# A change to a kernel

A Trainium2 kernel in raw Bass. Each change is traced through the code before it is run; then its result is given, and at the end why.

## The inputs

From the reference program:

~~~python
D_MODEL = 2048
BATCH = 1
SEQ = 256
DEPTH = 1
DEC_BATCH = 8
DEC_SEQ = 4
PAST_LEN = 256
PAGE_SIZE = 128
HEAD_DIM = 128
N_HEADS_TOTAL = D_MODEL // HEAD_DIM
N_HEADS_B = N_HEADS_TOTAL // 2
N_GROUPS_A = N_HEADS_TOTAL - N_HEADS_B
W_B = N_HEADS_B * HEAD_DIM
W_A = N_GROUPS_A * HEAD_DIM
D_MIX = W_A + W_B
CHUNK = 128
MOBA_BLOCK = 256
MOBA_TOPK = 3
MOBA_GATHER_ROWS = 64
NUM_BUCKETS = 32
MAX_DISTANCE = 1024
CONV_W = 3
D_FF = ((8 * D_MODEL // 3 + 127) // 128) * 128
ALPHA = (2 * DEPTH) ** 0.25
BETA = (8 * DEPTH) ** -0.25
LN_EPS = 1e-5
NEG_INF = -1e30
kernel_name = 'hymba_gmlp_moba_convffn_decoder_step'
_drawn_inputs = setup_inputs
def setup_inputs(seed: int = 0) -> dict:
    key = jax.random.key(seed)
    ks = jax.random.split(key, 32)
    f32 = jnp.float32
    n_pages = PAST_LEN // PAGE_SIZE
    n_used = DEC_BATCH * n_pages
    n_phys = n_used + max(1, n_used // 4)
    def nrm(k, shape, s):
        return jax.random.normal(k, shape, f32) * s
    page_table = jax.random.permutation(ks[0], n_phys)[:n_used].reshape(DEC_BATCH, n_pages).astype(jnp.int32)
    return {
        'x_prompt': nrm(ks[1], (BATCH, SEQ, D_MODEL), 1.0),
        'x_sample': nrm(ks[2], (DEC_BATCH, DEC_SEQ, D_MODEL), 1.0),
        'cache_k': nrm(ks[3], (DEPTH, n_phys, PAGE_SIZE, N_HEADS_B, HEAD_DIM), 1.0),
        'cache_v': nrm(ks[4], (DEPTH, n_phys, PAGE_SIZE, N_HEADS_B, HEAD_DIM), 1.0),
        'state_ffn_conv': nrm(ks[5], (DEPTH, DEC_BATCH, CONV_W - 1, 2 * D_FF), 1.0),
        'page_table': page_table,
        'c_prompt': nrm(ks[6], (BATCH, D_MODEL), 1.0),
        'c_sample': nrm(ks[7], (DEC_BATCH, D_MODEL), 1.0),
        'w_ada': nrm(ks[8], (DEPTH, D_MODEL, 6 * D_MODEL), 0.5 * D_MODEL ** -0.5),
        'b_ada': nrm(ks[9], (DEPTH, 6 * D_MODEL), 0.02),
        'w_in': nrm(ks[10], (DEPTH, D_MODEL, 3 * W_B + 2 * W_A), D_MODEL ** -0.5),
        'ln_sgu_g': 1.0 + nrm(ks[11], (DEPTH, W_A), 0.1),
        'ln_sgu_b': nrm(ks[12], (DEPTH, W_A), 0.02),
        'w_s': nrm(ks[13], (DEPTH, N_GROUPS_A, CHUNK, CHUNK), CHUNK ** -0.5),
        'b_s': 1.0 + nrm(ks[14], (DEPTH, N_GROUPS_A, CHUNK), 0.1),
        'rel_bias': nrm(ks[15], (NUM_BUCKETS, N_HEADS_B), 0.5),
        'norm_a_g': 1.0 + nrm(ks[16], (DEPTH, W_A), 0.1),
        'norm_b_g': 1.0 + nrm(ks[17], (DEPTH, W_B), 0.1),
        'w_out': nrm(ks[18], (DEPTH, D_MIX, D_MODEL), BETA * D_MIX ** -0.5),
        'ln1_g': 1.0 + nrm(ks[19], (DEPTH, D_MODEL), 0.1),
        'ln1_b': nrm(ks[20], (DEPTH, D_MODEL), 0.02),
        'w_up': nrm(ks[21], (DEPTH, D_MODEL, 2 * D_FF), D_MODEL ** -0.5),
        'w_conv': nrm(ks[22], (DEPTH, CONV_W, 2 * D_FF), CONV_W ** -0.5),
        'b_conv': nrm(ks[23], (DEPTH, 2 * D_FF), 0.02),
        'w_down': nrm(ks[24], (DEPTH, D_FF, D_MODEL), BETA * D_FF ** -0.5),
        'ln2_g': 1.0 + nrm(ks[25], (DEPTH, D_MODEL), 0.1),
        'ln2_b': nrm(ks[26], (DEPTH, D_MODEL), 0.02),
    }
def setup_inputs(seed=0):
    import zlib
    import numpy as np
    out = dict(_drawn_inputs(seed))
    spreads = {}
    factors = {'ln_sgu_b': 2.905,
     'b_s': 6.115,
     'norm_a_g': 5.522,
     'norm_b_g': 5.584,
     'ln1_b': 2.878,
     'b_conv': 8.0,
     'ln2_b': 2.907}
    for name, (base, spread) in spreads.items():
        noise = np.random.default_rng([zlib.crc32(name.encode()), seed]).standard_normal(out[name].shape)
        drawn = base * np.exp(spread * noise) if base else spread * noise
        out[name] = __import__('jax').numpy.asarray(drawn.astype(out[name].dtype))
    for name, factor in factors.items():
        out[name] = (out[name] * factor).astype(out[name].dtype)
    return out
~~~

## The kernel

This version passes the check below. Parts that the changes do not touch are left out, as marked.

~~~python
import math
from contextlib import ExitStack
import concourse.bass as bass
import numpy as np
from concourse import mybir
F32 = mybir.dt.float32
F32R = mybir.dt.float32r
I32 = mybir.dt.int32
ALU = mybir.AluOpType
ACT = mybir.ActivationFunctionType
AX = mybir.AxisListType
P = 128
D = 2048
SEQ = 256
NSEQ, TOK = 8, 4
SAMP = NSEQ * TOK
ROWS = SEQ + SAMP
HEADS = 8
# ... lines 19 to 21 left out
KT = D // P
FT = FF // P
BUCKETS, MAXDIST = 32, 1024
# ... lines 25 to 31 left out
OUT_BANKS = (2, 3)
SPREAD_BANKS = ((4, 5), (0, 1))
MODS = 9
SLAB = 2 * 4 * P
# ... lines 36 to 48 stand in the diff
S_UP = [S_OUT + 32, S_OUT + 128, S_OUT + 224]
S_DN = [S_UP[0] + 64, S_UP[1] + 64, S_UP[2] + 44]
def slab_columns(s):
    q = s - S_DN[2]
# ... lines 53 to 59 stand in the diff
GROUPS_BEFORE = [0, 8, 16]
ADA_STEPS = 16
# ... lines 62 to 84 stand in the diff
V_SG = V_CONV + 4 * 2 * FT
V_SB = V_SG + HEADS
V_ALL = V_SB + HEADS
# ... lines 88 to 91 left out
def buckets(n):
    nf = np.maximum(n, 1).astype(np.float32)
    half = BUCKETS // 2
# ... lines 95 to 113 left out
class Steps:
    def __init__(self, eng, sem):
        self.eng, self.sem, self.n, self.it, self.per, self.start = eng, sem, 0, None, 0, 0
    def link(self, ins):
        self.n += 1
        ins.then_inc(self.sem, 1)
        self.eng.wait_ge(self.sem, self.n if self.it is None else self.it * self.per + self.n)
    def enter(self, it, per):
        self.it, self.per, self.start = it, per, self.n
# ... lines 123 to 125 left out
        self.it = None
def decoder_layer_program(nc, io, n_phys):
    with ExitStack() as ctx:
        base = (nc.sbuf_base + 31) // 32 * 32
        ctx.enter_context(nc.sbuf_tensor("arena", [P, SBUF_BYTES // 4], F32))
# ... lines 131 to 139 left out
        T = KT * ROWS
        xT, _ = place("xT", [P, T])
        hH, o_h = place("hH", [P, T], F32R)
        hL, o_hl = place("hL", [P, T], F32R)
        modT, _ = place("modT", [P, 96 * MODS])
        vec, _ = place("vec", [P, V_ALL])
        cst, _ = place("cst", [P, C_ALL])
        ones, _ = place("ones", [P, P])
        cT, _ = place("cT", [P, KT * 32])
        raw, _ = place("raw", [P, RING * SLAB])
        wH, _ = place("wH", [P, RING * SLAB], F32R)
        wL, _ = place("wL", [P, RING * SLAB], F32R)
        ada, _ = place("ada", [P, RING * 1024])
        adaS, _ = place("adaS", [P, 512])
# ... lines 154 to 156 left out
        small, _ = place("small", [P, 160])
        cw, _ = place("cw", [P, 16])
        pages, _ = place("pages", [1, 16], I32)
        S4, o_s4 = place("S4", [P, 4 * ROWS])
        region = top
        proj, o_proj = place("proj", [P, 40 * ROWS])
# ... lines 163 to 166 left out
        mix, _ = place("mix", [P, 32 * ROWS], F32R, over=o_proj)
        adaX, _ = place("adaX", [P, 2 * 1024], over=o_h + 4 * H_SLOTS * ROWS)
        adaY, _ = place("adaY", [P, 2 * 1024], over=o_hl + 4 * H_SLOTS * ROWS)
        H32, _ = place("H32", [P, 4 * ROWS], over=o_v)
        hot, _ = place("hot", [BUCKETS + 1, REL_N], over=o_vn)
        rbias, _ = place("rbias", [BUCKETS + 1, HEADS], over=o_vn + 1568)
        bvec, _ = place("bvec", [HEADS, 2 * REL_N], over=o_vn + 1632)
        RRb, _ = place("RRb", [P, ROWS], over=o_vas)
        RRa, _ = place("RRa", [P, SEQ], over=o_hl + 17408)
        RRd, _ = place("RRd", [P, SAMP], over=o_h + 4384)
        VA0, _ = place("VA0", [P, 1024], over=o_h)
        VA1, _ = place("VA1", [P, 1024], over=o_hl)
        Lp, _ = place("Lp", [P, 2 * 384], over=o_va)
        Pp, _ = place("Pp", [P, 2 * 384], over=o_va + 3072)
        PTp, _ = place("PTp", [P, 2 * 384], over=o_va + 6144)
        BS, _ = place("BS", [P, 1024], over=o_vn)
        SG, _ = place("SG", [SAMP, 1024], over=o_s4)
        SH, _ = place("SH", [SAMP, 1024], over=o_past)
        SBi, _ = place("SBi", [P, 2 * ROWS], over=o_h)
        E4, _ = place("E4", [P, 2 * TOK], over=o_h + 2304)
        Qm, _ = place("Qm", [P, 2 * 256], over=o_h + 2336)
        Ls, _ = place("Ls", [P, 2 * ROWS], over=o_h + 4608)
        PTs, _ = place("PTs", [P, 4 * P], over=o_h + 6912)
        TB, _ = place("TB", [P, HEADS * 256], over=o_h + 9216)
        PN, _ = place("PN", [SAMP, 2 * P], over=o_h + 17408)
        KV0, _ = place("KV0", [P, 2048], over=o_hl + 9216)
        KV1, _ = place("KV1", [P, 2048], over=o_hl)
        KV2, _ = place("KV2", [P, 2048], over=o_h + 9216)
        PTm, _ = place("PTm", [P, 2 * 512], over=o_ws)
        OS, _ = place("OS", [P, 2 * P], over=o_bd)
# ... lines 197 to 199 left out
        U, _ = place("U", [P, 4 * UW])
        CV, o_cv = place("CV", [P, 4 * CW])
        SA, o_sa = place("SA", [P, 2 * CW])
        Ff, _ = place("Ff", [P, 2 * ROWS])
        E, _ = place("E", [P, 2 * FT * 18])
        WN, _ = place("WN", [P, 12 * ROWS], over=o_h)
        last_rows = [place(f"LR{r}", [n, 512], over=o_hl + 2048 * r)[0] for r, n in enumerate((P, P, SAMP))]
        H2, _ = place("H2", [P, 4 * ROWS], over=o_sa)
        adaF, _ = place("adaF", [P, 2 * 1024], over=o_ffH + 4 * 8 * ROWS)
        adaG, _ = place("adaG", [P, 2 * 1024], over=o_ffL + 4 * 8 * ROWS)
        ps = ctx.enter_context(nc.psum_tensor("ps", [P, 8, 512], F32))
        bias_rows = nc.dram_tensor("bias_rows", [2 * HEADS, REL_N], F32, kind="Internal").ap()
        ident = cst[:, C_ID:C_ID + P]
        KV3, _ = place("KV3", [P, 2048], over=o_v)
        KV = (KV0, KV1, KV2, KV3)
        def sem(name):
            return ctx.enter_context(nc.semaphore(name))
        raw_in = [sem(f"raw_in{i}") for i in range(RING)]
        ada_in = [sem(f"ada_in{i}") for i in range(ADA_RING)]
        hi_done = sem("hi_done")
        split_done = sem("split_done")
        used = sem("used")
        tile_done = sem("tile_done")
        ada_used = sem("ada_used")
        bank_full = [sem(f"bank_full{i}") for i in range(8)]
        bank_free = [sem(f"bank_free{i}") for i in range(8)]
        dve_step = sem("dve_step")
        small_in, rest_in, bias_in, gate_in, past_in = sem("small_in"), sem("rest_in"), sem("bias_in"), sem("gate_in"), sem("past_in")
        x_in, x_rest_in, c_in = sem("x_in"), sem("x_rest_in"), sem("c_in")
# ... lines 229 to 234 stand in the diff
        sgu_in, table_in = sem("sgu_in"), sem("table_in")
        var_ready, va_sd, va_rs, va_ready, gm_ready = sem("var_ready"), sem("va_sd"), sem("va_rs"), sem("va_ready"), sem("gm_ready")
        vas_done = sem("vas_done")
        logit_ready, exp_ready, prob_ready = sem("logit_ready"), sem("exp_ready"), sem("prob_ready")
        kv_in, kv_used = [sem("kv_in0"), sem("kv_in1"), sem("kv_in2"), sem("kv_in3")], sem("kv_used")
        qm_ready, ptm_ready, pages_in, tails_stored = sem("qm_ready"), sem("ptm_ready"), sem("pages_in"), sem("tails_stored")
        s_logit, s_exp, s_prob = sem("s_logit"), sem("s_exp"), sem("s_prob")
        sq_part, sq_ready, m_ready, mH_ready, m_split = (
            sem("sq_part"), sem("sq_ready"), sem("m_ready"), sem("mH_ready"), sem("m_split"))
        s4_ready, s4_copied = sem("s4_ready"), sem("s4_copied")
        ln_var, ln_sd, ln_root, mean_ready = sem("ln_var"), sem("ln_sd"), sem("ln_root"), sem("mean_ready")
        xn_ready, x1_ready, w_ready, y_ready, y_last = sem("xn_ready"), sem("x1_ready"), sem("w_ready"), sem("y_ready"), sem("y_last")
        h2_prompt, h2_32, h2H, h2_ready = sem("h2_prompt"), sem("h2_32"), sem("h2H"), sem("h2_ready")
        pads_set, past_ready, tails_ready = sem("pads_set"), sem("past_ready"), sem("tails_ready")
        conv_ready, silu_ready, ff32_ready, ffH_ready, ff_ready = (
            sem("conv_ready"), sem("silu_ready"), sem("ff32_ready"), sem("ffH_ready"), sem("ff_ready"))
        k_stored, v_stored, va_stored, stored = sem("k_stored"), sem("v_stored"), sem("va_stored"), sem("stored")
        taken, done = [1] * 5 + [0] * 3, [0] * 8
        JOBS = {}
        def take(pe, job, bank, it=0, per=0):
            if taken[bank]:
                pe.wait_ge(bank_free[bank], taken[bank] + it * per)
            JOBS[job] = (bank, done[bank], taken[bank], per)
            taken[bank] += 1
            return ps[:, bank, :]
# ... lines 260 to 262 left out
        def filled(eng, job, it=0):
            bank, n, _, per = JOBS[job]
            eng.wait_ge(bank_full[bank], n + 1 + it * per)
            return ps[:, bank, :]
        def release(ins, job):
            ins.then_inc(bank_free[JOBS[job][0]], 1)
        def released(eng, job, it=0):
            bank, _, n, per = JOBS[job]
            eng.wait_ge(bank_free[bank], n + 1 + it * per)
        def tile(t, k, lo=0, hi=ROWS):
            return t[:, k * ROWS + lo:k * ROWS + hi]
        def tiles(t, k, n, lo=0, hi=ROWS):
            if isinstance(k, int):
                v = t[:, k * ROWS:(k + n) * ROWS]
            else:
                v = t[:, bass.ds(k * ROWS, n * ROWS)]
            return v.rearrange("p (k c) -> p k c", k=n)[:, :, lo:hi]
        def spread(ap, *dims):
            return bass.AP(ap.tensor, ap.offset, [list(ap.ap[0])] + [list(d) for d in dims])
        def mods(k, n):
            if isinstance(k, int):
                v = modT[:, k * MODS:(k + n) * MODS]
            else:
                v = modT[:, bass.ds(k * MODS, n * MODS)]
            return (spread(v, [MODS, n], [0, SEQ]),
                    spread(v.rearrange("p (k c) -> p k c", k=n)[:, :, 1:MODS], [MODS, n], [1, NSEQ], [0, TOK]))
        def by_seq(v, n):
            return v.rearrange("p k (n t) -> p k n t", t=TOK)
        def ada_slot(slot, up=False):
            t = (ada, ada, ada, ada, adaF, adaF, adaG, adaG)[slot] if up else (ada, ada, ada, ada, adaX, adaX, adaY, adaY)[slot]
            o = (slot % 4 if slot < 4 else slot % 2) * 1024
            return t[:, o:o + 1024]
        def mix_hi(k):
            return tile(mix, 16 + k if k < 8 else k)
        def mix_lo(k):
            return tile(mix, 24 + k if k < 8 else k - 8)
        def mixed(k):
# ... lines 300 to 305 stand in the diff
        def root_at(a, lo):
            return (RRd[:, :] if lo else RRa[:, :]) if a == 0 else RRb[:, lo:SEQ if lo == 0 else ROWS]
        block = ctx.enter_context(nc.Block())
# ... lines 309 to 315 stand in the diff
                    w = (i % RING) * SLAB + (kk * n + t) * P
                    start, stop = first and kk == 0, last and kk == ktiles - 1
                    if start:
                        taking(t)
                    if arriving is not None and t == 0:
                        arriving(kk)
                    if between is not None:
                        between(t, kk)
                    out = ps[:, banks[t], 0:ROWS]
                    nc.tensor.matmul(out, wH[:, w:w + P], rhs_lo(kk), start=start, stop=False)
                    nc.tensor.matmul(out, wL[:, w:w + P], rhs_hi(kk), start=False, stop=False)
                    mm = nc.tensor.matmul(out, wH[:, w:w + P], rhs_hi(kk), start=False, stop=stop)
                    if kk == ktiles - 1 and t == n - 1:
                        mm.then_inc(used, 1)
                    elif stop:
                        mm.then_inc(tile_done, 1)
            def ada_slab(slot, turn, k, copies, bank=6, up=False):
                if k == 0:
                    pe.wait_ge(adaS_ready, copies)
                pe.wait_ge(ada_in[slot], turn * 16 + 16)
                src = ada_slot(slot, up)
# ... lines 337 to 339 left out
                mm.then_inc(ada_used, 1)
            def ada_half_slab(slot, turn, j, copies, bank):
                if j == 0 and copies:
                    pe.wait_ge(adaS_ready, copies)
                pe.wait_ge(ada_in[slot], turn * 16 + 16)
                src = ada_slot(slot)
                for kk in range(2):
                    k = 2 * j + kk
                    for c in range(4):
# ... lines 349 to 367 stand in the diff
                pe.wait_ge(adaS_ready, copies + 1)
                b = take(pe, job, bank, it, per)
                for j in range(blocks):
                    mm = nc.tensor.transpose(b[:, j * P:(j + 1) * P], adaS[:, j * P:(j + 1) * P], ident)
                fill(mm, job)
# ... lines 373 to 417 left out
            def joined_sums(job, parts_job, bank, parts, lo, hi):
                released(pe, parts_job)
                b = take(pe, job, bank)
                fill(nc.tensor.matmul(b[:, lo:hi], ones[:, :], parts, start=True, stop=True), job)
            def keep_busy(b, n):
# ... lines 423 to 450 stand in the diff
                if i == 51:
                    gate_rows(1)
# ... lines 453 to 691 left out
            for ph in range(3):
# ... lines 693 to 714 left out
                else:
                    for g in range(4):
                        for j in range(6):
                            if g == 0:
                                pe.wait_ge(ff_ready, GROUPS_BEFORE[2] + j + 1)
                            if g < 3:
                                products(S_DN[2] + 6 * g + j, 6 * g + j, lambda kk: tile(ffH, 2 * j + kk),
                                         lambda kk: tile(ffL, 2 * j + kk), range(4), j == 0, j == 5, ktiles=2 if j < 5 else 1,
                                         taking=lambda t: take(pe, ("down", 2, g, t), t))
                            else:
                                part, k = 2 * (j // 3), 4 * (j % 3)
                                products(S_DN[2] + 18 + j, 18 + j, lambda kk: tile(ffH, k + kk), lambda kk: tile(ffL, k + kk), (part, part + 1),
                                         j % 3 == 0, j % 3 == 2, ktiles=4 if j % 3 < 2 else 3,
                                         taking=lambda t: take(pe, ("down", 2, 3, part + t), part + t))
# ... lines 729 to 739 left out
        def _(sp):
            def load(s, source, index, slot, cols=SLAB):
                if not isinstance(s, int) or s >= RING:
                    sp.wait_ge(split_done, s - RING + 1)
                src = source[bass.ds(index, 1), :, :].rearrange("a p c -> (a p) c") if not isinstance(index, int) else source[index, :, :]
                sp.dma_start(raw[:, slot * SLAB:slot * SLAB + cols], src).then_inc(raw_in[slot], 16)
            def load_ada(a, slot):
                up = not isinstance(a, int)
                if up or a >= ADA_RING:
# ... lines 749 to 764 stand in the diff
                    sp.wait_ge(kv_used, 2 * NSEQ)
                for a in range(issued, limit):
                    load_ada(a, a % ADA_RING)
                issued = max(issued, limit)
# ... lines 769 to 777 left out
            with sp.Fori(0, 2) as u:
                for i in range(16):
                    load(u * 16 + (S_UP[0] + i + RING), io["w_up"], u * 16 + (i + RING), i % RING)
                    if i == RING:
                        sp.wait_ge(used, S_UP[0])
# ... lines 783 to 809 left out
            for c in (0, 1, 2, 3, 4, 6, 5, 7):
# ... lines 811 to 814 left out
                sp.dma_start(io["yT"][:, c * 2 * ROWS:(c + 1) * 2 * ROWS], xT[:, c * 2 * ROWS:(c + 1) * 2 * ROWS]).then_inc(stored, 16)
            sp.wait_ge(stored, 16 * 8)
        @block.scalar
        def _(act):
            def eps_col(i):
                return small[:, 140 + i:141 + i]
            def hi(s, n4, slot, cols=SLAB):
                act.wait_ge(raw_in[slot], n4 * 16 + 16)
                if not isinstance(s, int) or s >= RING:
                    act.wait_ge(used, s - RING + 1)
                o = slot * SLAB
                nc.scalar.activation(wH[:, o:o + cols], raw[:, o:o + cols], ACT.Copy).then_inc(hi_done, 1)
            def hi_ahead(s0, n0, i):
                j = i + AHEAD
                hi(s0 + j, n0 + j // RING, j % RING)
            def ada_copy(upto, bank=6, turn=None, cols=256):
                act.wait_ge(ada_used, upto)
                if turn is not None:
                    filled(act, turn)
# ... lines 834 to 840 stand in the diff
            def gelu(k, p):
                in_done(act, p)
                v = proj[:, k * ROWS:(k + 4) * ROWS]
# ... lines 844 to 850 left out
            def scale_va(r):
                n = P if r < 2 else SAMP
                nc.scalar.activation(va_rows(r), va_rows(r), ACT.Identity, scale=small[0:n, 42 + r:43 + r],
                                     bias=small[0:n, 45 + r:46 + r]).then_inc(va_ready, 1)
# ... lines 855 to 923 left out
            def attention():
# ... lines 925 to 953 left out
                for hh in range(2):
                    e = nc.scalar.activation(Ls[:, hh * ROWS:(hh + 1) * ROWS], Ls[:, hh * ROWS:(hh + 1) * ROWS], ACT.Exp,
                                             bias=small[:, 58 + hh:59 + hh], accum_out=small[:, 60 + hh:61 + hh])
# ... lines 957 to 977 left out
                nc.scalar.activation(tiles(proj, 8, 8, SEQ, ROWS), rows, ACT.Square).then_inc(sq_part, 1)
# ... lines 979 to 982 left out
                nc.scalar.activation(tiles(mix, 8, 8, SEQ, ROWS), tiles(proj, 0, 8, SEQ, ROWS), ACT.Copy).then_inc(mH_ready, 1)
                out_step(16)
# ... lines 985 to 1016 stand in the diff
                    if len(parts) >= late:
                        h_hi(parts[late - 1])
# ... lines 1019 to 1155 left out
            for k in range(12):
                y = nc.scalar.activation(tile(WN, k), b[:, 0:ROWS], ACT.Identity, scale=vec[:, V_G2 + k:V_G2 + k + 1],
                                         bias=vec[:, V_B2 + k:V_B2 + k + 1])
                if k % 2:
                    y.then_inc(w_ready, 1)
            for t in range(4):
                k, b = 12 + t, filled(act, ("back", t))
                y = nc.scalar.activation(tile(xT, k), b[:, 0:ROWS], ACT.Identity, scale=vec[:, V_G2 + k:V_G2 + k + 1],
                                         bias=vec[:, V_B2 + k:V_B2 + k + 1])
# ... lines 1165 to 1167 left out
        def _(dve):
            steps = Steps(dve, dve_step)
            vec_tt, vec_ts, vec_stt = nc.vector.tensor_tensor, nc.vector.tensor_scalar, nc.vector.scalar_tensor_tensor
            def lo(s, slot, cols=SLAB):
                dve.wait_ge(hi_done, s + 1)
                o = slot * SLAB
                vec_tt(wL[:, o:o + cols], raw[:, o:o + cols], wH[:, o:o + cols].bitcast(F32), ALU.subtract).then_inc(split_done, 1)
            def mod_finish(job, bases, it=0, gate=False, n=4):
                def entries(t, base_tile, w, at=0):
                    if isinstance(base_tile, int):
                        return t[:, at + base_tile * w:at + (base_tile + n) * w]
                    return t[:, bass.ds(base_tile * w + at, n * w)]
                b = filled(dve, job, it)
                for q, base_tile in enumerate(bases):
                    if n == 2:
                        ins = vec_tt(spread(entries(modT, base_tile, MODS), [MODS, 2], [1, MODS]), spread(b[:, 64 * q:64 * q + 1], [32, 2], [1, MODS]),
                                     spread(entries(vec, base_tile, 1, V_ADA), [1, 2], [0, MODS]), ALU.add)
                    else:
                        ins = vec_tt(spread(entries(modT, base_tile, MODS), [2 * MODS, 2], [MODS, 2], [1, MODS]),
                                     spread(b[:, 64 * q:64 * q + 1], [32, 2], [P, 2], [1, MODS]),
                                     spread(entries(vec, base_tile, 1, V_ADA), [2, 2], [1, 2], [0, MODS]), ALU.add)
                release(ins, job)
                released(dve, job, it)
                if gate:
                    for base_tile in bases:
                        v = entries(modT, base_tile, MODS)
                        ins = vec_ts(v, v, 1.0 / ALPHA, None, ALU.mult)
                    steps.link(ins)
# ... lines 1196 to 1202 stand in the diff
                vec_tt(dd, dd, shift, ALU.add)
# ... lines 1204 to 1212 stand in the diff
            def mask_gates():
                dve.wait_ge(rest_in, 32)
                dve.wait_ge(gate_in, 32)
# ... lines 1216 to 1307 left out
            nc.vector.memset(small[:, 140:141], EPS)
            nc.vector.memset(small[:, 141:142], EPS / ALPHA ** 2)
            dve.wait_ge(small_in, 16 * 2)
# ... lines 1311 to 1339 stand in the diff
                    if len(parts) >= late:
                        h_lo(parts[late - 1])
                    if late == 1 and len(parts) == 2:
                        modulate(parts[1])
                if i in TURN_AT:
# ... lines 1345 to 1355 stand in the diff
                sgu_step(i)
            def own_queries(n):
                if n >= 2:
# ... lines 1359 to 1737 left out
            for c in range(6):
                dve.wait_ge(w_ready, c + 1)
                x = tiles(xT, 2 * c, 2)
                vec_tt(x, x, tiles(WN, 2 * c, 2), ALU.add).then_inc(y_ready, 1)
                if c + 3 < 6:
                    scaled(1, c + 3)
        @block.gpsimd
        def _(pool):
            copy = nc.gpsimd.tensor_copy
# ... lines 1747 to 1753 stand in the diff
            pool.dma_start(cst[:, P:], io["cst"][:, P:]).then_inc(rest_in, 16)
            pool.dma_start(vec[:, V_G1:], io["vec"][:, V_G1:]).then_inc(rest_in, 16)
            released(pool, "bias")
            pool.dma_start(bias_rows[:, :].rearrange("(a h) c -> h a c", a=2), bvec[:, :].rearrange("h (a c) -> h a c", a=2)).then_inc(bvec_stored, 16)
            pool.wait_ge(h32_ready, 4)
# ... lines 1759 to 1851 left out
def kernel(**inputs):
    from concourse import bacc
    from concourse.bass_utils import run_bass_kernel_spmd
    a = {k: np.asarray(v) for k, v in inputs.items()}
    f = np.ascontiguousarray
# ... lines 1857 to 1865 stand in the diff
    tile_of = lambda k: slice(k * P, (k + 1) * P)
    def slab(w, ks, ns):
        return np.stack([w[tile_of(k)][:, np.concatenate([np.arange(n * P, (n + 1) * P) for n in ns])] for k in ks], 1).reshape(P, -1)
# ... lines 1869 to 1879 left out
    w_down_tail = f(np.stack([slab(w_down, (FT - 1,), range(4 * g, 4 * g + 4)) for g in range(3)]))
    w_down_last = f(np.stack([slab(w_down, range(40, 43), (n, n + 1)) for n in (12, 14)]))
    w_ada = a["w_ada"][0]
# ... lines 1883 to 1888 stand in the diff
    units = MOD_UNITS + [(0, ADA_STEPS, n, n + 4) for n in (G2, G2 + 8)]
    w_ada_s = f(np.stack([ada_slab_of(u, j) for u in units for j in range(u[1])]))
    c = np.zeros((32, D), np.float32)
# ... lines 1892 to 1894 left out
    vec = np.concatenate([col(a["b_ada"]), col(a["ln1_g"]), col(a["ln1_b"]), col(a["norm_a_g"]), col(a["norm_b_g"]),
# ... lines 1896 to 1918 left out
    io = {k: nc.dram_tensor(k, v.shape, mybir.dt.from_np(v.dtype), kind="ExternalInput").ap() for k, v in arrays.items()}
# ... lines 1920 to 1930 left out
    half = HEADS * P
# ... lines 1932 to 1935 left out
~~~

## The check

Each version is built for the chip and then run in the instruction-level simulator with its race detector on. The run must end, and the outputs must be finite and agree with the reference within bounds. A version can fail by a data race, a semaphore race, a deadlock, NaN or inf, wrong values, a read of memory that it has not written, or a refusal by the build. The simulator fills memory that was never written with NaN and refuses most reads of bytes that still belong to an earlier tile. The race detector takes semaphore waits and drains, with what follows from them, as order. Queue order serves between TensorE's matmuls and transposes, except in the row-tile case below; on another engine it does not order a compute instruction's write after an earlier compute instruction's read, whatever the distance. It also counts as data races, when nothing orders them, two engines on one PSUM bank and 32-partition quadrant, reads included; two matmuls from different row tiles of one tiling mode into one bank and quadrant; and two Pool instructions in which different Q7 cores both read or both write the same 16 partitions, the cores being counted from each operand's start partition. A wait on an engine's compute instruction covers its earlier compute instructions. Most reads of SBUF or PSUM bytes last written under another tensor's name are refused, padding included.

## Change 1, to the kernel above

~~~diff
--- before.py
+++ after.py
@@ -36,13 +36,31 @@
 RING = 4
 AHEAD = 3
 IN_GROUPS = 10
-CHUNKS = [(0, 2), (2, 2), (4, 4), (8, 4), (12, 4)]
+CHUNKS = [(0, 1), (0, 2), (2, 2), (4, 4), (8, 4), (12, 4)]
 LAST = len(CHUNKS) - 1
+ALONE = 24
 LAST_ORDER = [8, 9, 6, 7, 4, 5, 0, 1, 2, 3]
-def group_of(c, p):
-    return LAST_ORDER[p] if c == LAST else p
-IN_SLABS = [(c, g, half) for c, (_, nk) in enumerate(CHUNKS) for g in range(IN_GROUPS) for half in range(nk // 2)]
+def in_slabs():
+    out = [(0, 0, 1, p, 8, True, True) for p in range(0, ALONE, 8)]
+    p = 0
+    for n in (4, 8, 4, 8, 4, 8, 4):
+        out.append((1, 0, 2, p, n, True, True) if n == 4 else (1, 1, 1, p, n, True, True))
+        p += n
+    for c, (k, nk) in enumerate(CHUNKS[2:], 2):
+        for g in range(IN_GROUPS):
+            for half in range(nk // 2):
+                out.append((c, k + 2 * half, 2, 4 * g, 4, half == 0, half == nk // 2 - 1))
+    return out
+IN_SLABS = in_slabs()
 IN_N = len(IN_SLABS)
+MIXED = [t for j in range(3) for t in [*range(ALONE + 4 * j, ALONE + 4 * j + 4), *range(8 * j, 8 * j + 8)]] + [*range(ALONE + 12, ALONE + 16)]
+def in_tile(c, p):
+    if c == 1:
+        return MIXED[p]
+    return 4 * LAST_ORDER[p // 4] + p % 4 if c == LAST else p
+def in_bank(c, p):
+    return (p + 1) % 5 if c == 0 else p % 5
+IN_TD = [sum(n - 1 for _, _, _, _, n, _, stop in IN_SLABS[:s] if stop) for s in range(IN_N + 1)]
 UP_GROUPS = [8, 8, 5]
 S_IN = 0
 S_OUT = S_IN + IN_N
@@ -53,7 +71,7 @@
     if q >= 18 and q % 3 == 2:
         return 6 * P
     return SLAB // 2 if 0 <= q < 18 and q % 6 == 5 else SLAB
-TD_OUT = 3 * IN_GROUPS * len(CHUNKS)
+TD_OUT = IN_TD[IN_N]
 TD_OUT_B = TD_OUT + 8
 TD_UP = [TD_OUT_B + 3 * n - 1 for n in (4, 16, 28)]
 TD_DN = [TD_OUT_B + 3 * 12 - 1, TD_OUT_B + 3 * 24 - 1, TD_OUT_B + 3 * 33]
@@ -62,23 +80,23 @@
 A_UP = 160
 A_LATE = 116
 G1, SH2, SC2, G2 = 32, 48, 64, 80
-HALF = 8
+HALF, QUARTER = 8, 4
 ADA_RING, BURST = 8, 4
-MOD_UNITS = [(0, HALF, 0, 16), (8, HALF, 2, 18), (16, 16, 4, 20), (32, 16, 8, 24), (48, 16, G1, G1 + 4), (64, 16, 12, 28),
-             (80, 16, G1 + 8, G1 + 12), (96, 16, SH2, SH2 + 4), (112, 16, SC2, SC2 + 4), (128, 16, SH2 + 8, SH2 + 12),
+MOD_UNITS = [(0, QUARTER, 0, 16), (4, QUARTER, 1, 17), (8, HALF, 2, 18), (16, 16, 4, 20), (32, 16, 8, 24), (48, 16, G1, G1 + 4),
+             (64, 16, 12, 28), (80, 16, G1 + 8, G1 + 12), (96, 16, SH2, SH2 + 4), (112, 16, SC2, SC2 + 4), (128, 16, SH2 + 8, SH2 + 12),
              (144, 16, SC2 + 8, SC2 + 12)]
-GATE_UNITS = (4, 6)
-U_LAST_IN, U_SC2, U_SH2B, U_SC2B = 7, 8, 9, 10
-Q_UP = 11
-PARTS = {1: (1,), 2: (2, 3), 3: (4, 5), 5: (6, 7)}
-BURSTS = [3, 6, 8, 11, 14, 16] + [19 + 5 * k // 2 for k in range(20)] + [S_OUT + 15] + [S_OUT + 17 + 2 * k for k in range(7)]
+GATE_UNITS = (5, 7)
+U_SC2, U_SH2B, U_SC2B = 9, 10, 11
+Q_UP = 12
+PARTS = {2: (1,), 3: (2, 3), 4: (4, 5), 6: (6, 7)}
+BURSTS = [1, 4, 6, 8, 11, 14, 16] + [19 + 5 * k // 2 for k in range(20)] + [S_OUT + 15] + [S_OUT + 17 + 2 * k for k in range(7)]
 H_SLOTS = 8
 def ada_through(i):
-    return HALF + BURST * sum(b <= i for b in BURSTS)
+    return QUARTER + BURST * sum(b <= i for b in BURSTS)
 def ada_turn_of(a):
     return a // ADA_RING
 def ada_bank(q):
-    return 5 + q % 2 if q < U_SC2 else 6
+    return 5 + (q + 1) % 2 if q < U_SC2 else 6
 UNIT_END = {q: min(i for i in range(-1, S_UP[0]) if ada_through(i) >= a + n) for q, (a, n, _, _) in enumerate(MOD_UNITS) if 0 < q < U_SC2B}
 TURN_AT = {UNIT_END[q] + 1: q for q in UNIT_END}
 V_ADA, V_G1, V_B1, V_NA, V_NB, V_G2, V_B2, V_CONV = 0, 96, 112, 128, 136, 144, 160, 176
@@ -229,6 +247,7 @@
         c_silu = sem("c_silu")
         adaS_ready = sem("adaS_ready")
         h32_first, hH_first, h_first = sem("h32_first"), sem("hH_first"), sem("h_first")
+        hi_first, lo_first = sem("hi_first"), sem("lo_first")
         h32_ready, hH_ready, h_ready = sem("h32_ready"), sem("hH_ready"), sem("h_ready")
         gelu_ready, ws_ready = sem("gelu_ready"), sem("ws_ready")
         bvec_stored = sem("bvec_stored")
@@ -300,6 +319,11 @@
             return tile(proj, 24 + k if k < 8 else k - 8)
         def width(k):
             return ROWS if k < 8 else SEQ
+        def in_filled(eng, s, t):
+            if t < IN_SLABS[s][4] - 1:
+                eng.wait_ge(tile_done, IN_TD[s] + t + 1)
+            else:
+                eng.wait_ge(used, s + 1)
         def in_done(eng, p):
             for t in range(4):
                 released(eng, ("in", LAST, 4 * p + t))
@@ -309,7 +333,10 @@
         @block.tensor
         def _(pe):
             def products(s, i, rhs_hi, rhs_lo, banks, first, last, ktiles=2, taking=None, arriving=None, by_k=False, between=None):
-                pe.wait_ge(split_done, s + 1)
+                if isinstance(s, int) and s == 0:
+                    pe.wait_ge(lo_first, 1)
+                else:
+                    pe.wait_ge(split_done, s + 1)
                 n = len(banks)
                 order = [(t, kk) for kk in range(ktiles) for t in range(n)] if by_k else [(t, kk) for t in range(n) for kk in range(ktiles)]
                 for t, kk in order:
@@ -349,19 +376,28 @@
                         mm = nc.tensor.matmul(ps[32 * c:32 * c + 32, bank, 0:P], cT[:, 32 * k:32 * k + 32],
                                               src[:, 512 * kk + P * c:512 * kk + P * (c + 1)], start=(k == 0), stop=(k == ADA_STEPS - 1))
                 mm.then_inc(ada_used, 1)
+            def ada_quarter_slab(slot, turn, j, copies, bank):
+                if j == 0 and copies:
+                    pe.wait_ge(adaS_ready, copies)
+                pe.wait_ge(ada_in[slot], turn * 16 + 16)
+                src = ada_slot(slot)
+                for kk in range(2):
+                    for c in range(4):
+                        k = 4 * j + 2 * kk + c // 2
+                        mm = nc.tensor.matmul(ps[32 * c:32 * c + 32, bank, 0:P], cT[:, 32 * k:32 * k + 32], src[:, 512 * kk + P * c:512 * kk + P * (c + 1)],
+                                              start=(j == 0 and kk == 0), stop=(j == QUARTER - 1 and kk == 1))
+                mm.then_inc(ada_used, 1)
             def ada_next(a):
                 q = max(u for u in range(len(MOD_UNITS)) if MOD_UNITS[u][0] <= a)
                 first, n, _, _ = MOD_UNITS[q]
-                step = ada_half_slab if n == HALF else ada_slab
-                if a == MOD_UNITS[2][0]:
-                    released(pe, "bias")
+                step = {QUARTER: ada_quarter_slab, HALF: ada_half_slab}.get(n, ada_slab)
                 if a == MOD_UNITS[U_SC2][0]:
                     released(pe, "s PN")
                 step(a % ADA_RING, ada_turn_of(a), a - first, max(q - 1, 0) if q < U_SC2 else q, ada_bank(q))
             def bursts_after(i):
                 for a in range(ada_through(i - 1), ada_through(i)):
                     ada_next(a)
-                if i in TURN_AT:
+                if i in TURN_AT and TURN_AT[i] > 1:
                     q = TURN_AT[i]
                     ada_turn(q, ("turn", q), blocks=1 if MOD_UNITS[q][1] == HALF else 2)
             def ada_turn(copies, job, it=0, per=0, blocks=2, bank=7):
@@ -423,28 +459,33 @@
                 for k in range(n):
                     nc.tensor.matmul(b[:, 0:256], cT[:, 0:P], cT[:, 0:256], start=True, stop=True)
             pe.wait_ge(c_silu, 1)
-            for a in range(HALF):
+            for a in range(QUARTER):
                 ada_next(a)
-                if a >= 2:
+                if a >= 1:
                     keep_busy(ps[:, 0, :], 1)
             pe.wait_ge(small_in, 16 * 2)
             ada_turn(0, ("turn", 0), blocks=1)
-            keep_busy(ps[:, 0, :], 4)
-            for i, (c, g, half) in enumerate(IN_SLABS):
-                k0, nk = CHUNKS[c]
-                k = k0 + 2 * half
-                arriving = None
+            keep_busy(ps[:, 0, :], 3)
+            def second_half(t, kk):
+                if t == 4:
+                    pe.wait_ge(split_done, 1)
+            def second_turn(t, kk):
+                if t == 2:
+                    ada_turn(1, ("turn", 1), blocks=1)
+            for i, (c, k, nk, p0, n, start, stop) in enumerate(IN_SLABS):
                 if i == 0:
-                    arriving = lambda kk: pe.wait_ge(h_ready if kk else h_first, 1)
-                elif g == 0:
+                    pe.wait_ge(h_first, 1)
+                elif i == ALONE // 8:
+                    pe.wait_ge(h_ready, 1)
+                elif c > 1 and p0 == 0:
                     pe.wait_ge(h_ready, k // 2 + 1)
-                banks = [(4 * g + t) % 5 for t in range(4)]
-                products(i, i, lambda kk: tile(hH, (k + kk) % H_SLOTS), lambda kk: tile(hL, (k + kk) % H_SLOTS), banks, half == 0, half == nk // 2 - 1,
-                         taking=lambda t: take(pe, ("in", c, 4 * g + t), banks[t]), arriving=arriving, by_k=i == 0)
+                banks = [in_bank(c, p0 + t) for t in range(n)]
+                products(i, i, lambda kk: tile(hH, (k + kk) % H_SLOTS), lambda kk: tile(hL, (k + kk) % H_SLOTS), banks, start, stop, ktiles=nk,
+                         taking=lambda t: take(pe, ("in", c, p0 + t), banks[t]), between={0: second_half, 2: second_turn}.get(i))
                 bursts_after(i)
-                if i == 2:
+                if i == 11:
                     pe.wait_ge(bias_in, 32)
-                    b = take(pe, "bias", 5)
+                    b = take(pe, "bias", 7)
                     fill(nc.tensor.matmul(b[0:HEADS, 0:REL_N], rbias[:, :], hot[:, :], start=True, stop=True), "bias")
                 if i == 49:
                     gate_rows(0)
@@ -749,16 +790,24 @@
                     sp.wait_ge(ada_used, a - ADA_RING + 1)
                 src = io["w_ada"][bass.ds(a, 1), :, :].rearrange("a p c -> (a p) c") if up else io["w_ada"][a, :, :]
                 sp.dma_start(ada_slot(slot, up), src).then_inc(ada_in[slot], 16)
-            for a in range(HALF):
-                if a == HALF // 2:
-                    load(0, io["w_in"], 0, 0)
+            def load_x(k, n):
+                sp.dma_start(xT[:, k * ROWS:(k + n) * ROWS], io["xT"][:, k * ROWS:(k + n) * ROWS]).then_inc(x_in, 16)
+            for a in range(QUARTER):
                 load_ada(a, a)
-            sp.dma_start(xT[:, 0:2 * ROWS], io["xT"][:, 0:2 * ROWS]).then_inc(x_in, 16)
-            for s in range(1, RING):
-                load(s, io["w_in"], s, s)
-            issued = HALF
+            load(0, io["w_in"], 0, 0)
+            load_x(0, 1)
+            load(1, io["w_in"], 1, 1)
+            for a in range(QUARTER, QUARTER + 2):
+                load_ada(a, a)
+            load(2, io["w_in"], 2, 2)
+            for a in range(QUARTER + 2, 2 * QUARTER):
+                load_ada(a, a)
+            load_x(1, 1)
+            load(3, io["w_in"], 3, 3)
+            load_x(2, 2)
+            issued = 2 * QUARTER
             for i in range(-1, S_UP[0]):
-                limit = ada_through(i - 2) + (BURST if i < 2 else ADA_RING)
+                limit = ada_through(i - 2) + ADA_RING if i > 1 else issued + 2 * (i >= 0)
                 if i < S_OUT + 17:
                     limit = min(limit, A_LATE)
                 if issued <= A_LATE < limit:
@@ -834,7 +883,7 @@
                 nc.scalar.activation(adaS[:, 0:cols], ps[:, bank, 0:cols], ACT.Copy).then_inc(adaS_ready, 1)
             def unit_copy(q):
                 a, n, _, _ = MOD_UNITS[q]
-                ada_copy(a + n, ada_bank(q), ("turn", q - 1) if q else None, cols=P if n == HALF else 256)
+                ada_copy(a + n, ada_bank(q), ("turn", q - 1) if q else None, cols=256 if n == 16 else P)
             def h_hi(p):
                 act.wait_ge(h32_ready, p + 1)
                 nc.scalar.activation(tiles(hH, 2 * p % H_SLOTS, 2), tiles(H32, p % 2 * 2, 2), ACT.Copy).then_inc(hH_ready, 1)
@@ -985,32 +1034,46 @@
             act.dma_start(cT[:, :], io["cT"][:, :]).then_inc(c_in, 16)
             act.wait_ge(c_in, 16)
             nc.scalar.activation(cT[:, :], cT[:, :], ACT.Silu).then_inc(c_silu, 1)
-            hi(0, 0, 0)
             unit_copy(0)
+            act.wait_ge(raw_in[0], 16)
+            nc.scalar.activation(wH[:, 0:SLAB // 2], raw[:, 0:SLAB // 2], ACT.Copy).then_inc(hi_first, 1)
             act.wait_ge(h32_first, 1)
             nc.scalar.activation(tile(hH, 0), tile(H32, 0), ACT.Copy).then_inc(hH_first, 1)
+            nc.scalar.activation(wH[:, SLAB // 2:SLAB], raw[:, SLAB // 2:SLAB], ACT.Copy).then_inc(hi_done, 1)
+            def in_copy(i, t):
+                c, p0 = IN_SLABS[i][0], IN_SLABS[i][3]
+                in_filled(act, i, t)
+                release(nc.scalar.activation(tile(proj, in_tile(c, p0 + t)), ps[:, in_bank(c, p0 + t), 0:ROWS], ACT.Copy), ("in", c, p0 + t))
+            def in_hi(s):
+                hi(s, s // RING, s % RING)
+            in_hi(1)
+            for t in range(3, 8):
+                in_copy(0, t)
+            in_hi(2)
+            for t in range(3, 8):
+                in_copy(1, t)
+            unit_copy(1)
+            in_hi(3)
+            in_copy(2, 3)
             act.wait_ge(h32_ready, 1)
             nc.scalar.activation(tile(hH, 1), tile(H32, 1), ACT.Copy).then_inc(hH_ready, 1)
-            hi(1, 0, 1)
-            act.dma_start(xT[:, 2 * ROWS:4 * ROWS], io["xT"][:, 2 * ROWS:4 * ROWS]).then_inc(x_in, 16)
-            hi(2, 0, 2)
-            for i in range(IN_N + 1):
-                if i not in (1, 2, IN_N):
-                    hi_ahead(0, 0, i)
+            for t in range(4, 8):
+                in_copy(2, t)
+            in_hi(4)
+            for i in range(3, IN_N + 1):
+                if 10 < i < IN_N:
+                    in_hi(i + AHEAD)
                 if i in TURN_AT:
                     unit_copy(TURN_AT[i])
-                if i < IN_GROUPS:
-                    for t in range(4):
-                        k = 4 * i + t
-                        if t < 3:
-                            act.wait_ge(tile_done, 3 * i + t + 1)
-                        else:
-                            act.wait_ge(used, i + 1)
-                        release(nc.scalar.activation(tile(proj, k), ps[:, k % 5, 0:ROWS], ACT.Copy), ("in", 0, k))
-                if i == 2:
-                    hi_ahead(0, 0, 1)
-                    hi_ahead(0, 0, 2)
-                if i == 7:
+                if i < 10:
+                    if IN_SLABS[i][2] == 2:
+                        for t in range(4):
+                            in_copy(i, t)
+                    in_hi(i + 2)
+                if i == 10:
+                    in_hi(12)
+                    in_hi(13)
+                if i == 9:
                     act.dma_start(xT[:, 4 * ROWS:], io["xT"][:, 4 * ROWS:]).then_inc(x_rest_in, 16)
                 for late in (1, 2):
                     parts = PARTS.get(TURN_AT.get(i - late), ())
@@ -1196,7 +1259,7 @@
             def modulate(p):
                 slot, k = p % 2 * 2, 2 * p
                 if p == 1:
-                    dve.wait_ge(x_in, 32)
+                    dve.wait_ge(x_in, 48)
                 dd = by_seq(tiles(H32, slot, 2, SEQ, ROWS), 2)
                 scale, shift = mods(16 + k, 2)[1], mods(k, 2)[1]
                 steps.link(vec_tt(dd, by_seq(tiles(xT, k, 2, SEQ, ROWS), 2), scale, ALU.mult))
@@ -1204,9 +1267,29 @@
                 for t in range(2):
                     a, b = (16 + k + t) * MODS, (k + t) * MODS
                     ins = vec_ts(tile(H32, slot + t, 0, SEQ), tile(xT, k + t, 0, SEQ), modT[:, a:a + 1], modT[:, b:b + 1], ALU.mult, ALU.add)
-                    if p == 0 and t == 0:
-                        ins.then_inc(h32_first, 1)
                 ins.then_inc(h32_ready, 1)
+            def modulate_one(k, signal):
+                dve.wait_ge(x_in, 16 * k + 16)
+                dd = by_seq(tiles(H32, k, 1, SEQ, ROWS), 1)
+                a, b = (16 + k) * MODS, k * MODS
+                steps.link(vec_tt(dd, by_seq(tiles(xT, k, 1, SEQ, ROWS), 1), mods(16 + k, 1)[1], ALU.mult))
+                vec_tt(dd, dd, mods(k, 1)[1], ALU.add)
+                vec_ts(tile(H32, k, 0, SEQ), tile(xT, k, 0, SEQ), modT[:, a:a + 1], modT[:, b:b + 1], ALU.mult, ALU.add).then_inc(signal, 1)
+            def mod_finish_one(k):
+                b = filled(dve, ("turn", k))
+                out = spread(modT[:, k * MODS:k * MODS + 1], [16 * MODS, 2], [1, MODS])
+                steps.link(vec_tt(out, spread(b[:, 0:1], [32, 2], [1, MODS]), spread(vec[:, V_ADA + k:V_ADA + k + 1], [16, 2], [0, MODS]), ALU.add))
+                release(vec_tt(out, out, spread(b[:, 64:65], [32, 2], [1, MODS]), ALU.add), ("turn", k))
+                released(dve, ("turn", k))
+            def in_copy(i, t):
+                c, p0 = IN_SLABS[i][0], IN_SLABS[i][3]
+                in_filled(dve, i, t)
+                release(nc.vector.tensor_copy(tile(proj, in_tile(c, p0 + t)), ps[:, in_bank(c, p0 + t), 0:ROWS]), ("in", c, p0 + t))
+            def in_add(i, t):
+                c, p0 = IN_SLABS[i][0], IN_SLABS[i][3]
+                in_filled(dve, i, t)
+                out = tile(proj, in_tile(c, p0 + t))
+                release(vec_tt(out, ps[:, in_bank(c, p0 + t), 0:ROWS], out, ALU.add), ("in", c, p0 + t))
             def h_lo(p):
                 dve.wait_ge(hH_ready, p + 1)
                 vec_tt(tiles(hL, 2 * p % H_SLOTS, 2), tiles(H32, p % 2 * 2, 2), tiles(hH, 2 * p % H_SLOTS, 2).bitcast(F32), ALU.subtract).then_inc(h_ready, 1)
@@ -1311,29 +1394,39 @@
             for scale_at in (V_ADA + 16, V_ADA + SC2):
                 ins = vec_ts(vec[:, scale_at:scale_at + 16], vec[:, scale_at:scale_at + 16], 1.0, None, ALU.add)
             steps.link(ins)
-            lo(0, 0)
-            mod_finish(("turn", 0), (0, 16), n=2)
-            dve.wait_ge(x_in, 16)
-            modulate(0)
+            mod_finish_one(0)
+            modulate_one(0, h32_first)
+            dve.wait_ge(hi_first, 1)
+            vec_tt(wL[:, 0:SLAB // 2], raw[:, 0:SLAB // 2], wH[:, 0:SLAB // 2].bitcast(F32), ALU.subtract).then_inc(lo_first, 1)
             dve.wait_ge(hH_first, 1)
             vec_tt(tile(hL, 0), tile(H32, 0), tile(hH, 0).bitcast(F32), ALU.subtract).then_inc(h_first, 1)
+            dve.wait_ge(hi_done, 1)
+            vec_tt(wL[:, SLAB // 2:SLAB], raw[:, SLAB // 2:SLAB], wH[:, SLAB // 2:SLAB].bitcast(F32), ALU.subtract).then_inc(split_done, 1)
+            for i in range(2):
+                for t in range(3):
+                    in_copy(i, t)
+                lo(i + 1, i + 1)
+            in_copy(2, 0)
+            in_copy(2, 1)
+            mod_finish_one(1)
+            modulate_one(1, h32_ready)
+            in_copy(2, 2)
+            lo(3, 3)
             dve.wait_ge(hH_ready, 1)
             vec_tt(tile(hL, 1), tile(H32, 1), tile(hH, 1).bitcast(F32), ALU.subtract).then_inc(h_ready, 1)
-            lo(1, 1)
-            lo(2, 2)
-            for i in range(IN_N + 1):
+            lo(4, 4 % RING)
+            for i in range(3, IN_N + 1):
                 if i < IN_N:
-                    c, g, half = IN_SLABS[i]
-                    if c and half == CHUNKS[c][1] // 2 - 1:
-                        for t in range(4):
-                            k = 4 * g + t
-                            if t < 3:
-                                dve.wait_ge(tile_done, 3 * (IN_GROUPS * c + g) + t + 1)
-                            else:
-                                dve.wait_ge(used, i + 1)
-                            n = 4 * group_of(c, g) + t
-                            release(vec_tt(tile(proj, n), ps[:, k % 5, 0:ROWS], tile(proj, n), ALU.add), ("in", c, k))
-                if i < IN_N - 1:
+                    c, _, nk, _, n, _, stop = IN_SLABS[i]
+                    if stop and (c > 1 or nk == 1):
+                        for t in range(n):
+                            in_add(i, t)
+                if i < 10:
+                    lo(i + 2, (i + 2) % RING)
+                if i == 10:
+                    lo(12, 12 % RING)
+                    lo(13, 13 % RING)
+                if 10 < i < IN_N - 1:
                     lo(i + AHEAD, (i + AHEAD) % RING)
                 for late in (1, 2):
                     parts = PARTS.get(TURN_AT.get(i - late), ())
@@ -1345,11 +1438,11 @@
                     q = TURN_AT[i]
                     _, n, first, second = MOD_UNITS[q]
                     mod_finish(("turn", q), (first, second), gate=q in GATE_UNITS, n=2 if n == HALF else 4)
-                    if q == 2:
+                    if q == 3:
                         dve.wait_ge(x_rest_in, 16)
                     if q in PARTS:
                         modulate(PARTS[q][0])
-                if i == 4:
+                if i == 13:
                     b = filled(dve, "bias")
                     nc.vector.tensor_copy(bvec[:, 0:REL_N], spread(b[0:HEADS, REL_N - 1:REL_N], [-1, REL_N]))
                     release(nc.vector.tensor_copy(bvec[:, REL_N:2 * REL_N], b[0:HEADS, 0:REL_N]), "bias")
@@ -1747,7 +1840,7 @@
             pool.sem_inc(tails_ready, 1)
             pool.dma_start(cst[:, 0:P], io["cst"][:, 0:P]).then_inc(small_in, 16)
             pool.dma_start(vec[:, 0:V_G1], io["vec"][:, 0:V_G1]).then_inc(small_in, 16)
-            pool.wait_ge(h32_ready, 1)
+            pool.wait_ge(h32_ready, 2)
             pool.dma_start(hot[:, :], io["hot"][:, :]).then_inc(bias_in, 16)
             pool.dma_start(rbias[:, :], io["rbias"][:, :]).then_inc(bias_in, 16)
             pool.dma_start(pages[:, :], io["pages"][:, :]).then_inc(pages_in, 16)
@@ -1857,9 +1950,9 @@
     def rows_t(p, s):
         x = np.concatenate([p.reshape(SEQ, -1), s.reshape(SAMP, -1)], 0)
         return f(x.T.reshape(-1, P, ROWS).transpose(1, 0, 2).reshape(P, -1))
-    w_in = a["w_in"][0].reshape(KT, P, IN_GROUPS, 4, P)
-    w_in_s = f(np.stack([w_in[CHUNKS[c][0] + 2 * half:CHUNKS[c][0] + 2 * half + 2, :, group_of(c, g)].transpose(1, 0, 2, 3).reshape(P, -1)
-                         for c, g, half in IN_SLABS]))
+    w_in = a["w_in"][0].reshape(KT, P, 4 * IN_GROUPS, P)
+    w_in_s = f(np.stack([w_in[k:k + nk][:, :, [in_tile(c, p0 + t) for t in range(n)]].transpose(1, 0, 2, 3).reshape(P, -1)
+                         for c, k, nk, p0, n, _, _ in IN_SLABS]))
     w_out = a["w_out"][0]
     w_up = a["w_up"][0]
     w_down = a["w_down"][0]
@@ -1883,6 +1976,8 @@
     cols = lambda k, n: slice(k * P, (k + n) * P)
     def ada_slab_of(unit, j):
         _, n, first, second = unit
+        if n == QUARTER:
+            return np.concatenate([w_ada[tile_of(4 * j + 2 * kk + odd), cols(t, 1)] for kk in range(2) for odd in range(2) for t in (first, second)], 1)
         if n == HALF:
             return np.concatenate([w_ada[tile_of(k), cols(t, 2)] for k in (2 * j, 2 * j + 1) for t in (first, second)], 1)
         return np.concatenate([w_ada[tile_of(j), cols(t, 4)] for t in (first, second)], 1)
~~~

### Trace

1. The diff, in order.
 - `CHUNKS`, `IN_SLABS`, `MIXED`, `in_tile`, `in_bank`, `IN_TD`: new input slab order, eight-tile one-k slabs, banks 0-4, `tile_done` counts.
 - `QUARTER`, `MOD_UNITS`, `PARTS`, `BURSTS`, `ada_bank`: a split first ada unit, banks 5 and 6.
 - New semaphores `hi_first`, `lo_first`; helper `in_filled`.
 - PE: `products` waits `lo_first` for slab 0; `ada_quarter_slab`; `second_half`, `second_turn`; bias moves to bank 7 at i == 11.
 - SP: start order, three `load_x` on `x_in`, new `limit`.
 - ACT: split slab 0 copy, `in_copy`; its own `xT` load on `x_in` is removed.
 - DVE: `modulate` waits 48; `modulate_one`, `mod_finish_one`, `in_copy`, `in_add`, new loop.
 - Pool waits `h32_ready` 2; the host packing follows the new order.

2. Slab counts. Three slabs cover positions 0..23 at k = 0. The next seven (4, 8, 4, 8, 4, 8, 4) cover 40 positions. Then 10 + 20 + 20 + 20 = 70. `IN_N` = 80, as before, since 10 + 10 + 60 = 80. `MIXED` is 24-27, 0-7, 28-31, 8-15, 32-35, 16-23, 36-39. Tiles 0..23 get k = 0 and then k = 1; tiles 24..39 get both at once. `IN_TD[80]` = 21 + 33 + 120 = 174, and `products` increments `tile_done` n-1 times per stopping slab, so `TD_OUT` agrees.

3. Do the banks stay in rotation? c = 0 uses (p+1)%5, ending at p = 23 with bank 4; c = 1 starts on bank 0, and its 40 positions end on 4. In slab 0, t = 5 needs bank 1, held by t = 0. DVE runs `in_copy(0, 0)` after `split_done` 1, which PE awaits at t = 4 anyway. The wait is satisfiable, because `tile_done` 1 comes from t = 0.

4. Slab 0 halves. ACT copies columns 0..511 and raises `hi_first`; DVE subtracts and raises `lo_first`. With n = 8 and ktiles = 1, t = 0..3 read w = 0..511, so `lo_first` covers them. `second_half` waits `split_done` 1 at t = 4 for the rest. `h_first` covers hH/hL tile 0. Closed by these waits.

5. The quarter unit. Slab column 512·kk + 128·c holds c = 2·odd + t, and `cT` uses k = 4j + 2kk + c//2, which runs over 0..15. Quadrants 0 and 2 sum to the shift, 1 and 3 to the scale. `mod_finish_one` adds b[0], b[32] and the bias, links, then adds b[64], b[96]; each instruction has one PSUM tensor input. `released` orders the `modT` reads. Start flags sit at j = 0, kk = 0 on separate quadrants, so no group clears another.

6. Turn timing. `ada_through(1)` = 8, so unit 1 ends at i = 1 and `TURN_AT[2]` = 1; `bursts_after` skips it, since `second_turn` issues it in slab 2. Can that hang? PE waits `adaS_ready` 2 from `unit_copy(1)`, which ACT runs after `in_copy(1, 7)` and `in_hi(2)`; it needs `ada_used` 8, raised after slab 1. DVE then runs `mod_finish_one(1)` with banks for slab 2 t = 0, 1 already freed. Slab 2 t = 7 needs bank 4, held by t = 2, which DVE frees after `modulate_one(1)`. No cycle.

7. Later units: unit 2 ends at 4 + 12 = 16 (i = 6), unit 3 at 32 (i = 16), the last at 4 + 4·35 = 144. `PARTS` 2, 3, 4, 6 match tiles 2-3, 4-7, 8-11, 12-15. Bias takes bank 7 at i = 11, between turn 2 (i = 7) and turn 3 (i = 17); `take` orders it. Pool's `h32_ready` 2 comes from `modulate(1)` at DVE i = 7, before PE needs `bias_in`.

8. `in_add` reads tiles ACT wrote, such as tile 3 in slab 4. ACT's release of that bank was awaited by PE when p = 8 took bank 4, well before slab 4's `tile_done`. The chain orders it.

9. Weight ring: `in_hi(1..4)`, then 5..11, 12, 13, then i + 3. DVE's `lo` goes through the same numbers. `hi(4)` waits `used` 1. No slab is skipped or repeated.

10. The x loads. SP now issues `load_x(0, 1)`, `load_x(1, 1)` and `load_x(2, 2)`, each `.then_inc(x_in, 16)`. Between them stand only `load(1..3)` and `load_ada(4..7)`. `load` waits only when `s >= RING` (4), and `load_ada` only when `a >= ADA_RING` (8). So no wait lies between the three. Readers are `dve.wait_ge(x_in, 16 * k + 16)`, giving 16 for k = 0 and 32 for k = 1, and then 48 in `modulate(1)`.

11. Does anything else order those increments? In the old code the second load sat on ACT after `act.wait_ge(h32_ready, 1)`, which followed DVE's `x_in` 16 wait; that ordering left with the ACT line. The Trainium skill, DMA page, says completion is not FIFO per issuing engine, and that two DMAs in flight sharing one semaphore can let a threshold pass before the earlier one has landed. Each DMA's sixteen increments come from several engines, and for HWDGE the sequencer may write some at once. So 16 on `x_in` can be made of increments from loads 0, 1 and 2, and 32 likewise. Only 48 is a total over all of them.

12. The other shared semaphores in the printed lines wait for a total (`small_in` 32, `bias_in` 32), while `raw_in` and `ada_in` are per slot. `x_in` is the one waited at partial values with later DMAs already issuable.

13. SP `limit`: at i = 0 it is 10 and at i = 1 it is 12; `load_ada(8..11)` wait `ada_used` 1..4, which the prologue reaches. No hang there.

14. Weighing. The rotation, bank, turn and ring changes all close. The fault found is the wait on `x_in` at 16 and 32, reachable by increments of different unordered DMAs, and met at the first `modulate_one`. The bytes of `xT` tiles 0 and 1 would be unordered with it too, but the ambiguous wait itself comes first. The forecast is a semaphore race.

Verdict before the run: it fails with a semaphore race (chance of passing: 16 in 100).

### Result

The version failed with a semaphore race.

~~~text
SemaphoreRace: DVE (I-10458) waits for semaphore $139 x_in >= 16, which can be met by SP (I-7784) (incremented it to 16) and also by SP (I-7793) (incremented it to 48): on hardware the wait may pass after either.
~~~

## Trying a fix

Steps 10 and 11 found this fault. The waiter, DVE I-10458, is `modulate_one(0, h32_first)` at `x_in` >= 16. SP I-7784 brought the count to 16 and SP I-7793 to 48, two of the three `load_x` transfers. Here each transfer is given its own count, so `x_in` becomes three semaphores.

~~~diff
--- before.py
+++ after.py
@@ -244,5 +244,5 @@
         dve_step = sem("dve_step")
         small_in, rest_in, bias_in, gate_in, past_in = sem("small_in"), sem("rest_in"), sem("bias_in"), sem("gate_in"), sem("past_in")
-        x_in, x_rest_in, c_in = sem("x_in"), sem("x_rest_in"), sem("c_in")
+        x_in, x_rest_in, c_in = [sem(f"x_in{i}") for i in range(3)], sem("x_rest_in"), sem("c_in")
         c_silu = sem("c_silu")
         adaS_ready = sem("adaS_ready")
@@ -792,5 +792,5 @@
                 sp.dma_start(ada_slot(slot, up), src).then_inc(ada_in[slot], 16)
             def load_x(k, n):
-                sp.dma_start(xT[:, k * ROWS:(k + n) * ROWS], io["xT"][:, k * ROWS:(k + n) * ROWS]).then_inc(x_in, 16)
+                sp.dma_start(xT[:, k * ROWS:(k + n) * ROWS], io["xT"][:, k * ROWS:(k + n) * ROWS]).then_inc(x_in[k], 16)
             for a in range(QUARTER):
                 load_ada(a, a)
@@ -1260,5 +1260,5 @@
                 slot, k = p % 2 * 2, 2 * p
                 if p == 1:
-                    dve.wait_ge(x_in, 48)
+                    dve.wait_ge(x_in[2], 16)
                 dd = by_seq(tiles(H32, slot, 2, SEQ, ROWS), 2)
                 scale, shift = mods(16 + k, 2)[1], mods(k, 2)[1]
@@ -1270,5 +1270,5 @@
                 ins.then_inc(h32_ready, 1)
             def modulate_one(k, signal):
-                dve.wait_ge(x_in, 16 * k + 16)
+                dve.wait_ge(x_in[k], 16)
                 dd = by_seq(tiles(H32, k, 1, SEQ, ROWS), 1)
                 a, b = (16 + k) * MODS, k * MODS
~~~

The loads start at tiles 0, 1 and 2, so `x_in[k]` receives exactly one increment of 16, and each DVE wait asks for that total of the tiles it reads. No issue order changes, hence no new cycle. Two more semaphores are taken. The remaining risks are a left-out line that still uses `x_in` as one semaphore, and a second fault in the new slab order that this stop hid. The printed chains close, so passing is likely. Chance of passing: 77 in 100.

The patched version passed the check.

The forecast held: the patched version passed, so no printed or left-out line needed `x_in` as one semaphore, and no second fault showed in the check; it was not run on a chip. The patch cures the fault. Each `x_in[k]` has one DMA behind it, the issue order stays, and no overlap or part of the change is given up. The four hunks were tested only together.

## Why change 1 failed

For a wait at a partial count of several DMAs' increments, an increment that it did not count must be ordered after the wait, or after the increments that it counted. Before the change, ACT's `act.wait_ge(h32_ready, 1)` supplied that: the signal came from `modulate(0)`, behind DVE's wait for 16.

That a partial count can be met by another DMA's increments comes from the message and the Trainium skill's DMA page. A chip could read `xT` tiles 0 or 1 before they land.

The trace in hindsight. The forecast before the run was right. Steps 10 and 11 decided it, and they hold. The ACT wait stays in the code but no longer stands before the second load.

Step 7 is false in "the last at 4 + 4·35 = 144": 144 is `ada_through`'s final value and the end of unit 10, `(128, 16, ...)`; the last unit, `(144, 16, ...)`, ends at 160.

Step 9 goes past the printed lines in "DVE's `lo` goes through the same numbers": the printed ACT loop ends at `in_hi(82)` (i = 79), DVE's at `lo(81)` (i < `IN_N - 1`). "No slab is skipped or repeated" thus rests beyond 81 on left-out lines.

The patched version keeps the rotation, bank, turn and ring code and passes, so those doubts close for the simulator.

To carry over. When a change splits a load into several DMAs on one semaphore, or moves one to another queue, check for every wait below the total that the increments it does not count are ordered after it or after the increments that it counts, and see which wait that gave this order the moved line no longer stands behind.
